# A change to a kernel

A Trainium2 kernel in Tile. Each change is traced through the code before it is run; then its result is given, and at the end why.

## The inputs

From the reference program:

~~~python
D_MODEL = 1024
BATCH = 1
SEQ = 512
DEPTH = 2
SSM_WIDTH = D_MODEL
MLSTM_WIDTH = D_MODEL
MIX_WIDTH = SSM_WIDTH + MLSTM_WIDTH
SSM_GROUP = 16
SSM_GROUPS = SSM_WIDTH // SSM_GROUP
SSM_STATE = 64
MLSTM_HEADS = 4
MLSTM_HEAD_DIM = MLSTM_WIDTH // MLSTM_HEADS
CONV_WIDTH = 4
MLSTM_CHUNK = 64
IN_COLS = 2 * SSM_WIDTH + 3 * MLSTM_WIDTH
EPS = 1e-6
kernel_name = "hybrid_s5_mlstm_parallel_heads"
_first_inputs = setup_inputs
_narrow_inputs = setup_inputs
~~~

The reference program's inputs, by name, type and shape:

~~~text
x: float32 [1, 512, 1024]
c: float32 [1, 1024]
norm_gain: float32 [2, 1024]
w_mod: float32 [2, 1024, 3072]
b_mod: float32 [2, 3072]
w_in: float32 [2, 1024, 5120]
ssm_lambda_re: float32 [2, 64, 64]
ssm_lambda_im: float32 [2, 64, 64]
ssm_log_dt: float32 [2, 64]
ssm_b_re: float32 [2, 64, 64, 16]
ssm_b_im: float32 [2, 64, 64, 16]
ssm_c_re: float32 [2, 64, 16, 64]
ssm_c_im: float32 [2, 64, 16, 64]
ssm_d: float32 [2, 1024]
ssm_w_glu: float32 [2, 1024, 1024]
ssm_b_glu: float32 [2, 1024]
ssm_out_gain: float32 [2, 1024]
m_conv_w: float32 [2, 4, 1024]
m_conv_b: float32 [2, 1024]
m_wq: float32 [2, 4, 256, 256]
m_wk: float32 [2, 4, 256, 256]
m_wv: float32 [2, 4, 256, 256]
m_w_gates: float32 [2, 3072, 8]
m_b_igate: float32 [2, 4]
m_b_fgate: float32 [2, 4]
m_norm_gain: float32 [2, 1024]
m_skip: float32 [2, 1024]
w_out: float32 [2, 2048, 1024]
final_gain: float32 [1024]
~~~

## The kernel

This version passes the check below. Parts that the changes do not touch are left out, as marked.

~~~python
import math
from contextlib import ExitStack
import concourse.bass as bass
import concourse.tile as tile
from concourse import mybir
from concourse._compat import with_exitstack
from concourse.masks import make_identity
F32 = mybir.dt.float32
F32R = mybir.dt.float32r
I32 = mybir.dt.int32
AF = mybir.ActivationFunctionType
ALU = mybir.AluOpType
PSUM = bass.MemoryType.PSUM
DRAM = bass.MemoryType.DRAM
P = 128
D = 1024
T = 512
KT = D // P
NL = 2
H = 4
DH = 256
G = 64
NS = 64
CG = 16
LCH = 8
NCH = T // LCH
EPS = 1e-6
_VEC = [("norm_gain", 8), ("b_mod", 24), ("b_glu", 8), ("out_gain", 8), ("conv_w", 32),
        ("conv_b", 8), ("m_gain", 8), ("skip", 8), ("final_gain", 8)]
VO = {}
_o = 0
for _n, _w in _VEC:
    VO[_n] = _o
    _o += _w
NV = _o
NM = 23
NW = 3
NY = 4
NSS = 11
@with_exitstack
def hybrid_trunk(ctx: ExitStack, tc: tile.TileContext, xT, c_col, vecs, w_mod, w_in, w_glu, w_out,
                 wqkv, wqkvT, wg, gb, s5p, s5b, s5c, s5d, outT, dbg=None):
    nc = tc.nc
    V, S, PE, GP, SY = nc.vector, nc.scalar, nc.tensor, nc.gpsimd, nc.sync
    const = ctx.enter_context(tc.tile_pool(name="const", bufs=1))
    mp = ctx.enter_context(tc.tile_pool(name="mp", bufs=NM))
    wp = ctx.enter_context(tc.tile_pool(name="wp", bufs=NW))
    yp = ctx.enter_context(tc.tile_pool(name="yp", bufs=NY))
    sp = ctx.enter_context(tc.tile_pool(name="sp", bufs=NSS))
    big = ctx.enter_context(tc.tile_pool(name="big", bufs=1))
    small = ctx.enter_context(tc.tile_pool(name="small", bufs=2))
    pp = ctx.enter_context(tc.tile_pool(name="pp", bufs=3, space=PSUM))
    pq = ctx.enter_context(tc.tile_pool(name="pq", bufs=4, space=PSUM))
    pg = ctx.enter_context(tc.tile_pool(name="pg", bufs=1, space=PSUM))
    dr = ctx.enter_context(tc.tile_pool(name="dr", bufs=1, space=DRAM))
    ctx.enter_context(tc.manual_schedule(engines={mybir.EngineType.SP, mybir.EngineType.PE}))
    ld = nc.sync.dma_start
    sto = nc.scalar.dma_start
    def mt(shape, dt=F32, name="m"):
        return mp.tile(shape, dt, tag="m", name=name)
    def wraw(shape, name):
        return wp.tile(shape, F32, tag="wr", name=name)
    def whl(shape, name):
        return (wp.tile(shape, F32R, tag="wh", name="wh_" + name),
                wp.tile(shape, F32R, tag="wl", name="wl_" + name))
    def sw_(shape, name):
        return sp.tile(shape, F32, tag="sw", bufs=3, name=name)
    def st_(shape, dt=F32, name="s"):
        return sp.tile(shape, dt, tag="s", name=name)
    def ptile(shape, name="q"):
        return pq.tile(shape, F32, tag="q", name=name)
    def r32(ap):
        return ap.bitcast(F32)
    def split(hi, lo, src, eng=None):
        S.activation(out=hi, in_=src, func=AF.Copy)
        (eng or V).tensor_tensor(out=lo, in0=src, in1=r32(hi), op=ALU.subtract)
    def rsqrt(out, x, shape):
        y = out
        V.tensor_scalar(out=y.bitcast(I32), in0=x.bitcast(I32), scalar1=-0.5,
                        scalar2=1597463007.0, op0=ALU.mult, op1=ALU.add)
        t = small.tile(shape, F32, tag="rs_t", name="rs_t")
        for _ in range(3):
            V.tensor_tensor(out=t, in0=y, in1=y, op=ALU.mult)
            V.scalar_tensor_tensor(out=t, in0=t, scalar=-0.5, in1=x, op0=ALU.mult, op1=ALU.mult)
            V.scalar_tensor_tensor(out=y, in0=t, scalar=1.5, in1=y, op0=ALU.add, op1=ALU.mult)
    ident = const.tile([P, P], F32, name="ident")
    make_identity(nc, ident)
    zeros = const.tile([P, T], F32, name="zeros")
    V.memset(zeros, 0.0)
    ones = const.tile([P, 2], F32, name="ones")
    V.memset(ones, 1.0)
    inv_d = const.tile([P, 1], F32, name="inv_d")
    V.memset(inv_d, 1.0 / D)
    sgn = const.tile([P, 1], F32, name="sgn")
    V.memset(sgn[0:64], -1.0)
    V.memset(sgn[64:128], 1.0)
    maskneg = const.tile([P, P], F32, name="maskneg")
    V.memset(maskneg, 0.0)
    GP.affine_select(out=maskneg, in_=maskneg, pattern=[[1, P]], base=0, channel_multiplier=-1,
                     compare_op=ALU.is_ge, fill=-1e30)
    onehot = const.tile([H, H, P], F32, name="onehot")
    V.tensor_copy(out=onehot, in_=ident[0:H, 0:H].unsqueeze(2).to_broadcast([H, H, P]))
    vec = const.tile([P, NL, NV], F32, name="vec")
    ld(out=vec, in_=vecs.rearrange("l p v -> p l v"))
    ccol = const.tile([P, KT], F32, name="ccol")
    ld(out=ccol, in_=c_col)
    gbt = const.tile([H, NL, 2], F32, name="gbt")
    ld(out=gbt, in_=gb.rearrange("l h t -> h l t"))
    spar = const.tile([P, NL, 3, G], F32, name="spar")
    ld(out=spar, in_=s5p.rearrange("l p t g -> p l t g"))
    def vcol(l, name, i):
        o = VO[name] + i
        return vec[:, l, o:o + 1]
    sc_t = const.tile([P, KT], F32, name="sc_t")
    S.activation(out=sc_t, in_=ccol, func=AF.Tanh, scale=0.5)
    silc = const.tile([P, KT], F32, name="silc")
    V.scalar_tensor_tensor(out=silc, in0=sc_t, scalar=1.0, in1=ccol, op0=ALU.add, op1=ALU.mult)
    V.tensor_scalar(out=silc, in0=silc, scalar1=0.5, scalar2=None, op0=ALU.mult)
    hb_glu = const.tile([P, NL, KT], F32, name="hb_glu")
    hskip = const.tile([P, NL, KT], F32, name="hskip")
    hgain = const.tile([P, NL, KT], F32, name="hgain")
    for dst, nm in ((hb_glu, "b_glu"), (hskip, "skip"), (hgain, "out_gain")):
        V.tensor_scalar(out=dst, in0=vec[:, :, VO[nm]:VO[nm] + KT], scalar1=0.5, scalar2=None,
                        op0=ALU.mult)
    Cp = [dr.tile([P, G, P], F32, name=f"Cp{l}") for l in range(NL)]
    K2 = [dr.tile([CG, G, 2 * LCH - 1, CG], F32, name=f"K2{l}") for l in range(NL)]
    Ud = [dr.tile([LCH, D, NCH], F32, name=f"Ud{l}") for l in range(NL)]
    Yd = [dr.tile([LCH, D, NCH], F32, name=f"Yd{l}") for l in range(NL)]
    Gd = [dr.tile([2, D, T], F32, name=f"Gd{l}") for l in range(NL)]
    X1 = dr.tile([D, T], F32, name="X1")
    a8r = const.tile([P, NL, 2, 32], F32, name="a8r")
    a8i = const.tile([P, NL, 2, 32], F32, name="a8i")
    def s5_params(l):
        cnt = [0]
        tmp = [mt([P, 16, G], name="part0"), st_([P, 8, G], name="part1")]
        def w_():
            cnt[0] += 1
            i = cnt[0] - 1
            return tmp[i // 16][:, i % 16]
        pw_ = mt([P, 2, G, 8], name="pw")
        tw = mt([P, 2, G, 8], name="tw")
        t0 = small.tile([P, 2, G], F32, tag="t0", name="t0")
        lre, lim, ldt = spar[:, l, 0], spar[:, l, 1], spar[:, l, 2]
        dt, mag, ph, n, sn, cs, ar, ai = (w_() for _ in range(8))
        S.activation(out=dt, in_=ldt, func=AF.Exp)
        V.tensor_tensor(out=mag, in0=lre, in1=dt, op=ALU.mult)
        S.activation(out=mag, in_=mag, func=AF.Exp)
        V.tensor_tensor(out=ph, in0=lim, in1=dt, op=ALU.mult)
        magic = 1.5 * 2.0 ** 23
        V.tensor_scalar(out=n, in0=ph, scalar1=1.0 / (2 * math.pi), scalar2=magic,
                        op0=ALU.mult, op1=ALU.add)
        V.tensor_scalar(out=n, in0=n, scalar1=magic, scalar2=None, op0=ALU.subtract)
# ... lines 153 to 157 left out
        V.tensor_scalar(out=ph, in0=ph, scalar1=0.5, scalar2=None, op0=ALU.mult)
        S.activation(out=cs, in_=ph, func=AF.Abs)
        V.tensor_scalar(out=cs, in0=cs, scalar1=-1.0, scalar2=math.pi / 2, op0=ALU.mult, op1=ALU.add)
        S.activation(out=sn, in_=ph, func=AF.Sin)
        S.activation(out=cs, in_=cs, func=AF.Sin)
        V.tensor_tensor(out=ai, in0=sn, in1=cs, op=ALU.mult)
        V.scalar_tensor_tensor(out=ai, in0=ai, scalar=2.0, in1=mag, op0=ALU.mult, op1=ALU.mult)
        V.tensor_tensor(out=sn, in0=sn, in1=sn, op=ALU.mult)
        V.tensor_scalar(out=sn, in0=sn, scalar1=-2.0, scalar2=1.0, op0=ALU.mult, op1=ALU.add)
        V.tensor_tensor(out=ar, in0=sn, in1=mag, op=ALU.mult)
# ... lines 168 to 170 left out
        V.tensor_copy(out=pr[:, :, 1], in_=ar)
        V.tensor_copy(out=pi[:, :, 1], in_=ai)
        u = st_([P, G, 8], name="pu")
        def cmul(orr, oi, xr, xi, yr, yi, uu):
            V.tensor_tensor(out=orr, in0=xr, in1=yr, op=ALU.mult)
            V.tensor_tensor(out=uu, in0=xi, in1=yi, op=ALU.mult)
            V.tensor_tensor(out=orr, in0=orr, in1=uu, op=ALU.subtract)
            V.tensor_tensor(out=oi, in0=xr, in1=yi, op=ALU.mult)
            V.tensor_tensor(out=uu, in0=xi, in1=yr, op=ALU.mult)
            V.tensor_tensor(out=oi, in0=oi, in1=uu, op=ALU.add)
# ... lines 181 to 196 left out
        V.tensor_tensor(out=den, in0=lre, in1=lre, op=ALU.mult)
        V.tensor_tensor(out=t, in0=lim, in1=lim, op=ALU.mult)
        V.tensor_tensor(out=den, in0=den, in1=t, op=ALU.add)
        V.reciprocal(out=den, in_=den)
        V.tensor_scalar(out=am, in0=ar, scalar1=-1.0, scalar2=None, op0=ALU.add)
        V.tensor_tensor(out=cr, in0=am, in1=lre, op=ALU.mult)
        V.tensor_tensor(out=t, in0=ai, in1=lim, op=ALU.mult)
        V.tensor_tensor(out=cr, in0=cr, in1=t, op=ALU.add)
        V.tensor_tensor(out=cr, in0=cr, in1=den, op=ALU.mult)
        V.tensor_tensor(out=ci, in0=ai, in1=lre, op=ALU.mult)
        V.tensor_tensor(out=t, in0=am, in1=lim, op=ALU.mult)
        V.tensor_tensor(out=ci, in0=ci, in1=t, op=ALU.subtract)
        V.tensor_tensor(out=ci, in0=ci, in1=den, op=ALU.mult)
        wr, wi = st_([P, G, 8], name="wr"), st_([P, G, 8], name="wi")
        def arrange(o1, o2, xr, xi):
            V.tensor_copy(out=o1[0:64], in_=xr[0:64])
            V.tensor_scalar(out=o1[64:128], in0=xi[64:128], scalar1=-1.0, scalar2=None, op0=ALU.mult)
            V.tensor_scalar(out=o2[0:64], in0=xi[0:64], scalar1=-1.0, scalar2=None, op0=ALU.mult)
            V.tensor_scalar(out=o2[64:128], in0=xr[64:128], scalar1=-1.0, scalar2=None, op0=ALU.mult)
# ... lines 216 to 218 left out
        shp = [P, G, 8]
        cmul(wr, wi, pr, pi, c1r.unsqueeze(2).to_broadcast(shp), c1i.unsqueeze(2).to_broadcast(shp), u)
        arrange(tw[:, 0], tw[:, 1], wr, wi)
        V.tensor_scalar(out=pi, in0=pi, scalar1=sgn, scalar2=None, op0=ALU.mult)
        return pw_, t0, tw
    def zero_k2(l):
        z = zeros[0:CG, 0:(LCH - 1) * CG]
        sto(out=K2[l][:, :, 0:LCH - 1, :].rearrange("c g k d -> c g (k d)"),
                     in_=z.unsqueeze(1).to_broadcast([CG, G, (LCH - 1) * CG]))
    GB = 8
    def s5_in_prep(l, pw_, t0, bws):
        kt = mt([P, G, CG], name="kt")
        for b in range(G // GB):
            gs = slice(b * GB, b * GB + GB)
            bt_in = st_([P, 2, GB, CG], name="bt_in")
            ld(out=bt_in, in_=s5b[l, :, :, gs, :])
            ct_in = st_([P, 2, GB, CG], name="ct_in")
            ld(out=ct_in, in_=s5c[l, :, :, gs, :])
            shp = [P, GB, LCH, CG]
            bt = mt(shp, name="bt")
            bu = mt(shp, name="bu")
            V.tensor_tensor(out=bt, in0=pw_[:, 0, gs, :].unsqueeze(3).to_broadcast(shp),
                            in1=bt_in[:, 0].unsqueeze(2).to_broadcast(shp), op=ALU.mult)
            V.tensor_tensor(out=bu, in0=pw_[:, 1, gs, :].unsqueeze(3).to_broadcast(shp),
                            in1=bt_in[:, 1].unsqueeze(2).to_broadcast(shp), op=ALU.mult)
            V.tensor_tensor(out=bt, in0=bt, in1=bu, op=ALU.add)
            c0 = small.tile([P, GB, CG], F32, tag="c0", name="c0")
            c0u = small.tile([P, GB, CG], F32, tag="c0u", name="c0u")
            shc = [P, GB, CG]
            V.tensor_tensor(out=c0, in0=t0[:, 0, gs].unsqueeze(2).to_broadcast(shc), in1=ct_in[:, 0], op=ALU.mult)
            V.tensor_tensor(out=c0u, in0=t0[:, 1, gs].unsqueeze(2).to_broadcast(shc), in1=ct_in[:, 1], op=ALU.mult)
            V.tensor_tensor(out=c0, in0=c0, in1=c0u, op=ALU.add)
            kps = ptile([P, GB, CG], "kps")
            for g in range(GB):
                PE.matmul(kps[:, g, :], lhsT=bt[:, g].rearrange("p k c -> p (k c)"),
                          rhs=c0[:, g, :], start=True, stop=True)
            S.activation(out=kt[:, gs, :], in_=kps, func=AF.Copy)
            bp = mt([P, GB, P], name="bp")
            for hf in range(2):
                tp = ptile([P, 4, P], "tp")
                for g in range(4):
                    PE.transpose(tp[:, g, :], bt[:, 4 * hf + g].rearrange("p k c -> p (k c)"), ident)
                S.activation(out=bp[:, 4 * hf:4 * hf + 4, :], in_=tp, func=AF.Copy)
            bws.append(bp)
            if b == G // GB - 1:
                dd = small.tile([CG, G], F32, tag="dd", name="dd")
                ld(out=dd, in_=s5d[l])
                ddg = mt([CG, G, CG], name="ddg")
                V.tensor_tensor(out=ddg, in0=dd.unsqueeze(2).to_broadcast([CG, G, CG]),
                                in1=ident[0:CG, 0:CG].unsqueeze(1).to_broadcast([CG, G, CG]), op=ALU.mult)
                V.tensor_tensor(out=kt[0:CG], in0=kt[0:CG], in1=ddg, op=ALU.add)
                for tau in range(LCH):
                    sto(out=K2[l][:, :, LCH - 1 + tau, :], in_=kt[tau * CG:(tau + 1) * CG])
            yield
    def s5_out_prep(l, tw):
        for b in range(G // GB):
            gs = slice(b * GB, b * GB + GB)
            ct_in = st_([P, 2, GB, CG], name="ct_in2")
            ld(out=ct_in, in_=s5c[l, :, :, gs, :])
            shp = [P, GB, LCH, CG]
            cw = yp.tile(shp, F32, tag="y", name="cp")
            cu = yp.tile(shp, F32, tag="y", name="cu")
            GP.tensor_tensor(out=cw, in0=tw[:, 0, gs, :].unsqueeze(3).to_broadcast(shp),
                             in1=ct_in[:, 0].unsqueeze(2).to_broadcast(shp), op=ALU.mult)
            GP.tensor_tensor(out=cu, in0=tw[:, 1, gs, :].unsqueeze(3).to_broadcast(shp),
                             in1=ct_in[:, 1].unsqueeze(2).to_broadcast(shp), op=ALU.mult)
            GP.tensor_tensor(out=cw, in0=cw, in1=cu, op=ALU.add)
            sto(out=Cp[l][:, gs, :], in_=cw.rearrange("p g k c -> p g (k c)"))
            yield
    def s5_out_w(l, b):
        gs = slice(b * GB, b * GB + GB)
        cw = mt([P, GB, P], name="cw")
        ld(out=cw, in_=Cp[l][:, gs, :])
        dw = mt([P, GB, P], name="dw")
        for u in range(LCH):
            ld(out=dw[u * CG:(u + 1) * CG],
               in_=K2[l][:, gs, u:u + LCH, :].rearrange("c g k d -> c g (k d)"))
        return cw, dw
    modc = const.tile([P, NL, 24], F32, name="modc")
    def mod_part(l, part):
        acc = mt([P, D], name="macc")
        for k in range(KT):
            wt = wraw([P, D], "wmod")
            ld(out=wt, in_=w_mod[l, k * P:(k + 1) * P, part * D:(part + 1) * D])
            if k == 0:
                V.tensor_scalar(out=acc, in0=wt, scalar1=silc[:, 0:1], scalar2=None, op0=ALU.mult)
            else:
                V.scalar_tensor_tensor(out=acc, in0=wt, scalar=silc[:, k:k + 1], in1=acc,
                                       op0=ALU.mult, op1=ALU.add)
            if k == KT - 1:
                ps = ptile([P, KT], "mps")
                for m in range(KT):
                    PE.matmul(ps[:, m:m + 1], lhsT=acc[:, m * P:(m + 1) * P], rhs=ones[:, 0:1],
                              start=True, stop=True)
                o = VO["b_mod"] + part * KT
                V.tensor_tensor(out=modc[:, l, part * KT:(part + 1) * KT], in0=ps, in1=vec[:, l, o:o + KT],
                                op=ALU.add)
                if part == 1:
                    g = VO["norm_gain"]
                    V.scalar_tensor_tensor(out=modc[:, l, 8:16], in0=modc[:, l, 8:16], scalar=1.0,
                                           in1=vec[:, l, g:g + 8], op0=ALU.add, op1=ALU.mult)
            yield
    def rstd_rows(acc, eps, mul=1.0):
        ss = ptile([P, 4], "ss")
        for j in range(4):
            PE.matmul(ss[:, j:j + 1], lhsT=acc[:, j * P:(j + 1) * P], rhs=inv_d, start=True, stop=True)
        xs = small.tile([P, 4], F32, tag="ss_x", name="ss_x")
        V.tensor_scalar(out=xs, in0=ss, scalar1=eps, scalar2=None, op0=ALU.add)
        rs = small.tile([P, 4], F32, tag="ss_r", name="ss_r")
        rsqrt(rs, xs, [P, 4])
        row = ptile([P, T], "row")
        for j in range(4):
            PE.matmul(row[:, j * P:(j + 1) * P], lhsT=rs[:, j:j + 1].to_broadcast([P, P]), rhs=ident,
                      start=True, stop=True)
        return row
    def sumsq(acc, x, first):
        if first:
            S.activation(out=acc, in_=x, func=AF.Square)
        else:
            q = st_([P, T], name="sq")
            S.activation(out=q, in_=x, func=AF.Square)
            GP.tensor_tensor(out=acc, in0=acc, in1=q, op=ALU.add)
    def load_w(src, name):
        raw = wraw([P, KT, P], name="wr_" + name)
        ld(out=raw, in_=src.rearrange("(k p) n -> p k n", p=P))
        hi, lo = whl([P, KT, P], name)
        split(hi, lo, raw, GP)
        return hi, lo
    def mm3(ps, w, a, first, last):
        PE.matmul(ps, lhsT=w[0], rhs=a[0], start=first, stop=False)
        PE.matmul(ps, lhsT=w[0], rhs=a[1], start=False, stop=False)
        PE.matmul(ps, lhsT=w[1], rhs=a[0], start=False, stop=last)
    def proj(ps, w, acts, first=True, last=True):
        for k in range(KT):
            mm3(ps, (w[0][:, k, :], w[1][:, k, :]), acts[k], first and k == 0, last and k == KT - 1)
    def pair_tiles(dt, name):
        return [mt([P, 2, T], dt, name=f"{name}{i}") for i in range(4)]
    def acts_of(hi, lo):
        return [(hi[k // 2][:, k % 2, :], lo[k // 2][:, k % 2, :]) for k in range(KT)]
    def step(gen, n=1):
        if gen is not None:
            for _ in range(n):
                next(gen, None)
    def chain(*gens):
        for g in gens:
            yield from g
    x_t = big.tile([P, KT, T], F32, tag="big", name="x")
    ld(out=x_t, in_=xT.rearrange("(k p) n -> p k n", p=P))
    step(chain(mod_part(0, 1), mod_part(0, 0)), 99)
    mods = chain(mod_part(0, 2), mod_part(1, 1), mod_part(1, 0), mod_part(1, 2))
    acc0 = st_([P, T], name="acc_x")
    for k in range(KT):
        sumsq(acc0, x_t[:, k, :], k == 0)
    xrow = rstd_rows(acc0, EPS)
    for l in range(NL):
        zero_k2(l)
    par = [None] * NL
    bws = [[] for _ in range(NL)]
    preps = [None] * NL
    outps = [None] * NL
    def start_prep(l):
        par[l] = s5_params(l)
        preps[l] = s5_in_prep(l, par[l][0], par[l][1], bws[l])
        outps[l] = s5_out_prep(l, par[l][2])
    for l in range(NL):
        hh = pair_tiles(F32R, "hh")
        hl = pair_tiles(F32R, "hl")
        for i in range(4):
            for j in range(2):
                k = 2 * i + j
                V.tensor_tensor(out=x_t[:, k], in0=x_t[:, k], in1=xrow, op=ALU.mult)
                V.tensor_scalar(out=x_t[:, k], in0=x_t[:, k], scalar1=modc[:, l, 8 + k:9 + k],
                                scalar2=modc[:, l, k:k + 1], op0=ALU.mult, op1=ALU.add)
                split(hh[i][:, j], hl[i][:, j], x_t[:, k], GP if k % 2 else V)
        hact = acts_of(hh, hl)
        if l == 0:
            start_prep(0)
        def ssm_in_unit(m):
            w = load_w(w_in[l, :, m * P:(m + 1) * P], "si")
            ps = pp.tile([P, T], F32, tag="p", name="ps_si")
            proj(ps, w, hact)
            ut = st_([P, LCH, NCH], name="ut")
            S.activation(out=ut, in_=ps.rearrange("p (n s) -> p s n", s=LCH), func=AF.Copy)
            sto(out=Ud[l][:, m * P:(m + 1) * P, :].rearrange("s c n -> c s n"), in_=ut)
        xms = [None] * H
        xc = [mt([P, 2, T], F32, name=f"xc{h}") for h in range(H)]
        vf = [None] * H
        def min_unit(m):
            h, j = divmod(m, 2)
            if j == 0:
                xms[h] = mt([P, 2, T], name="xm")
            w = load_w(w_in[l, :, 2 * D + m * P:2 * D + (m + 1) * P], "mi")
            ps = pp.tile([P, T], F32, tag="p", name="ps_mi")
            proj(ps, w, hact)
            xm = xms[h]
            S.activation(out=xm[:, j], in_=ps, func=AF.Copy)
            cv = st_([P, T], name="cv")
            V.tensor_scalar(out=cv, in0=xm[:, j], scalar1=vcol(l, "conv_w", 3 * 8 + m),
                            scalar2=vcol(l, "conv_b", m), op0=ALU.mult, op1=ALU.add)
            for tap in range(3):
                sh = 3 - tap
                V.scalar_tensor_tensor(out=cv[:, sh:], in0=xm[:, j, 0:T - sh],
                                       scalar=vcol(l, "conv_w", tap * 8 + m), in1=cv[:, sh:],
                                       op0=ALU.mult, op1=ALU.add)
            th = st_([P, T], name="cth")
            S.activation(out=th, in_=cv, func=AF.Tanh, scale=0.5)
            V.scalar_tensor_tensor(out=xc[h][:, j], in0=th, scalar=1.0, in1=cv, op0=ALU.add, op1=ALU.mult)
        gm = pg.tile([P, 16, 8], F32, tag="g", name="gm")
        gw = {}
        def fold_unit(h):
            if h == 0:
                gw["t"] = mt([P, 24, 8], name="wgt")
                ld(out=gw["t"], in_=wg[l])
                V.tensor_scalar(out=gw["t"][:, 8:16], in0=gw["t"][:, 8:16], scalar1=1.0 / 16, scalar2=None,
                                op0=ALU.mult)
            wgt = gw["t"]
            wT = []
            for t3 in range(3):
                t_ = sw_([P, 2, DH], "wT")
                ld(out=t_, in_=wqkvT[l, t3, h].rearrange("(e p) d -> p e d", p=P))
                wT.append(t_)
            for dtl in range(2):
                ds_ = slice(dtl * P, (dtl + 1) * P)
                for n in range(4):
                    ti, e = divmod(n, 2)
                    PE.matmul(gm[:, 2 * h + dtl, :], lhsT=wT[ti][:, e, ds_],
                              rhs=wgt[:, ti * 8 + 2 * h + e, :], start=n == 0, stop=n == 3)
                for e in range(2):
                    PE.matmul(gm[:, 8 + 2 * h + dtl, :], lhsT=wT[2][:, e, ds_],
                              rhs=wgt[:, 16 + 2 * h + e, :], start=e == 0, stop=e == 1)
            if h == H - 1:
                gmf = small.tile([P, 16, 8], F32, tag="gmf", name="gmf")
                V.tensor_scalar(out=gmf[:, 0:8], in0=gm[:, 0:8], scalar1=0.5, scalar2=None, op0=ALU.mult)
                V.tensor_copy(out=gmf[:, 8:16], in_=gm[:, 8:16])
                gl = [mt([P, 8, P], F32R, name=f"gl{i}") for i in range(2)]
                gw["gl"] = gl
                for i in range(2):
                    for j in range(2):
                        V.tensor_copy(out=gl[i][:, 4 * j:4 * j + 4], in_=zeros.rearrange("p (a b) -> p a b", a=4))
                    src = gmf[:, 8 * i:8 * i + 8]
                    for j in range(2):
                        V.tensor_copy(out=gl[i][:, :, 32 * j:32 * j + 4], in_=src[:, :, 4 * j:4 * j + 4])
                        V.tensor_tensor(out=gl[i][:, :, 64 + 32 * j:68 + 32 * j], in0=src[:, :, 4 * j:4 * j + 4],
                                        in1=r32(gl[i][:, :, 32 * j:32 * j + 4]), op=ALU.subtract)
                gw["ps"] = pg.tile([P, T], F32, tag="g", name="gps")
        def gate_mm(h, s_, hi, lo):
            for j in range(2):
                for t_, ap in enumerate((hi, lo)):
                    PE.matmul(gw["ps"], lhsT=gw["gl"][1 - s_][:, 2 * h + j, :], rhs=ap[:, j, :],
                              start=(h == 0 and s_ == 0 and j == 0 and t_ == 0),
                              stop=(h == 3 and s_ == 1 and j == 1 and t_ == 1))
# ... lines 470 to 496 left out
        def ub_load():
            for b in range(4):
                u = yp.tile([P, 16, NCH], F32, tag="y", name="ub")
                for tau in range(LCH):
                    ld(out=u[tau * CG:(tau + 1) * CG],
                       in_=Ud[l][LCH - 1 - tau, b * 256:(b + 1) * 256, :].rearrange("(g c) n -> c g n", c=CG))
                ub.append(u)
        def v5_unit(b):
            if b == 0:
                s5["st"] = big.tile([P, NCH, 2, 32], F32, tag="big", name="st")
                V.memset(s5["st"][:, 0], 0.0)
            st = s5["st"]
            vps = ptile([P, GB, NCH], "vps")
            for g in range(GB):
                gg = b * GB + g
                PE.matmul(vps[:, g, :], lhsT=bws[l][b][:, g, :], rhs=ub[gg // 16][:, gg % 16, :],
                          start=True, stop=True)
            g2, p0 = divmod(b * GB, 32)
            for r in range(2):
                S.activation(out=st[64 * g2:64 * g2 + 64, 1:NCH, r, p0:p0 + GB],
                             in_=vps[64 * r:64 * r + 64, :, 0:NCH - 1].rearrange("p g n -> p n g"),
                             func=AF.Copy)
        def scan_gen():
            st = s5["st"]
            for n in range(1, NCH):
                ta = small.tile([P, 2, 32], F32, tag="sc_a", name="sc_a")
                tb = small.tile([P, 2, 32], F32, tag="sc_b", name="sc_b")
                V.tensor_tensor(out=ta, in0=a8r[:, l], in1=st[:, n - 1], op=ALU.mult)
                V.tensor_tensor(out=tb, in0=a8i[:, l], in1=st[:, n - 1, ::-1, :], op=ALU.mult)
                V.tensor_tensor(out=ta, in0=ta, in1=st[:, n], op=ALU.add)
                V.tensor_tensor(out=st[:, n], in0=ta, in1=tb, op=ALU.add)
                yield
        yts = {}
        def y5_unit(b8):
# ... lines 531 to 546 left out
            for g in range(GB):
                PE.matmul(yps[:, g, :], lhsT=dw[:, g, :], rhs=ub[b][:, hf * GB + g, :],
                          start=True, stop=False)
                PE.matmul(yps[:, g, :], lhsT=cw[:, g, :], rhs=sc[:, g, :], start=False, stop=True)
            q = st_([P, GB, NCH], name="gq")
            S.activation(out=q, in_=yps, func=AF.Square)
            V.scalar_tensor_tensor(out=q, in0=q, scalar=1.0 / 0.044715, in1=yps, op0=ALU.add, op1=ALU.mult)
            S.activation(out=q, in_=q, func=AF.Tanh, scale=math.sqrt(2 / math.pi) * 0.044715)
            V.scalar_tensor_tensor(out=yt[:, hf * GB:(hf + 1) * GB, :], in0=q, scalar=1.0, in1=yps,
                                   op0=ALU.add, op1=ALU.mult)
            if hf == 1:
                for j in range(LCH):
                    sto(out=Yd[l][j, b * 256:(b + 1) * 256, :].rearrange("(g c) n -> c g n", c=CG),
                        in_=yt[j * CG:(j + 1) * CG])
        def gate_unit(which, m):
            o = (4 * D, D)[which]
            w = load_w(w_in[l, :, o + m * P:o + (m + 1) * P], "ga")
            ps = pp.tile([P, T], F32, tag="p", name="ps_ga")
            proj(ps, w, hact)
            th = st_([P, T], name="gath")
            S.activation(out=th, in_=ps, func=AF.Tanh, scale=0.5)
            V.scalar_tensor_tensor(out=th, in0=th, scalar=1.0, in1=ps, op0=ALU.add, op1=ALU.mult)
            sto(out=Gd[l][which, m * P:(m + 1) * P, :], in_=th)
        sgo = [None] * H
        wos = {}
        def o_unit(u):
            h, t2 = divmod(u, 2)
            if t2 == 0:
                sgo[h] = mt([P, 4, DH], name="sgo")
                wo = []
                for kh2 in range(2):
                    raw = wraw([P, 4, DH], "wr_o")
                    ld(out=raw, in_=w_in[l, kh2 * 512:(kh2 + 1) * 512,
                                         3 * D + h * DH:3 * D + (h + 1) * DH]
                       .rearrange("(k p) n -> p k n", p=P))
                    whi, wlo = whl([P, 4, DH], "o")
                    split(whi, wlo, raw, GP)
                    wo.append((whi, wlo))
                wos[h] = wo
            wo = wos[h]
            ps = pp.tile([P, 2, DH], F32, tag="p", name="ps_o")
            for tt in range(2):
                i = 2 * t2 + tt
                ts = slice(i * P, (i + 1) * P)
                for k in range(KT):
                    a = (hact[k][0][:, ts], hact[k][1][:, ts])
                    b_ = (wo[k // 4][0][:, k % 4, :], wo[k // 4][1][:, k % 4, :])
                    mm3(ps[:, tt, :], a, b_, k == 0, k == KT - 1)
            S.activation(out=sgo[h][:, 2 * t2:2 * t2 + 2, :], in_=ps, func=AF.Tanh, scale=0.5)
        rows = {}
        def gate_rows():
            gps = gw["ps"]
            def row(name):
                return st_([H, T], name="row_" + name)
# ... lines 601 to 615 left out
        def gate_cols():
            cps = ptile([P, 2, 4, H], "cps")
            for q_, src in enumerate((rows["gi"], rows["mm"])):
                for j in range(4):
                    PE.transpose(cps[:, q_, j, :], src[:, j * P:(j + 1) * P], ident[0:H, 0:H])
            rcol = small.tile([P, 4, H], F32, tag="rcol", name="rcol")
            V.tensor_copy(out=rcol, in_=cps[:, 0])
            ecol = small.tile([P, 4, H], F32, tag="ecol", name="ecol")
            S.activation(out=ecol, in_=cps[:, 1], func=AF.Exp, scale=-1.0)
            rows.update(rcol=rcol, ecol=ecol)
        hd = [dict() for _ in range(H)]
        def qk_unit(h):
            xch = yp.tile([P, 2, T], F32R, tag="y", name="xch2")
            xcl = yp.tile([P, 2, T], F32R, tag="y", name="xcl2")
# ... lines 630 to 653 left out
        def s_unit(h):
# ... lines 655 to 658 left out
            pa_h = wp.tile([P, 1024], F32R, tag="wh", name="pa_h")
            pa_l = wp.tile([P, 1024], F32R, tag="wl", name="pa_l")
# ... lines 661 to 688 left out
        def pv_unit(h):
# ... lines 690 to 692 left out
            mv = small.tile([P, 4, 2], F32, tag="mv", name="mv")
            rc = small.tile([P, 4], F32, tag="rc", name="rc")
            for j in range(4):
# ... lines 696 to 703 left out
                bs = small.tile([P, 6], F32, tag="bs", name="bs")
# ... lines 705 to 708 left out
            var = small.tile([P, 4], F32, tag="var", name="var")
# ... lines 710 to 712 left out
            rs = small.tile([P, 4], F32, tag="ln_r", name="ln_r")
# ... lines 714 to 740 left out
        def y_load():
            for i in range(4):
                y2[i] = yp.tile([P, 2, LCH, NCH], F32, tag="y", name="y2")
                yh[i] = mt([P, 2, T], F32R, name="yh")
                yl[i] = mt([P, 2, T], F32R, name="yl")
                for e in range(2):
                    ld(out=y2[i][:, e], in_=Yd[l][:, (2 * i + e) * P:(2 * i + e + 1) * P, :].rearrange("j c n -> c j n"))
                for e in range(2):
                    split(yh[i][:, e].rearrange("p (n j) -> p n j", j=LCH),
                          yl[i][:, e].rearrange("p (n j) -> p n j", j=LCH),
                          y2[i][:, e].rearrange("p j n -> p n j"))
            gy["act"] = acts_of(yh, yl)
            gy["acc"] = st_([P, T], name="acc_y")
        def glu_unit(m):
            w = load_w(w_glu[l, :, m * P:(m + 1) * P], "gl")
            ps = pp.tile([P, T], F32, tag="p", name="ps_gl")
            proj(ps, w, gy["act"])
            th = st_([P, T], name="gth")
            S.activation(out=th, in_=ps, func=AF.Tanh, scale=0.25, bias=hb_glu[:, l, m:m + 1])
            yv = y2[m // 2][:, m % 2].rearrange("p j n -> p n j")
            V.scalar_tensor_tensor(out=yv, in0=th.rearrange("p (n j) -> p n j", j=LCH), scalar=1.0, in1=yv,
                                   op0=ALU.add, op1=ALU.mult)
            accy = gy["acc"]
            if m == 0:
                S.activation(out=accy.rearrange("p (n j) -> p n j", j=LCH), in_=yv, func=AF.Square)
            else:
                q = st_([P, T], name="sq")
                S.activation(out=q.rearrange("p (n j) -> p n j", j=LCH), in_=yv, func=AF.Square)
                GP.tensor_tensor(out=accy, in0=accy, in1=q, op=ALU.add)
        sh_ = [None] * 4
        sl_ = [None] * 4
        def s_gate(yrow):
            for i in range(4):
                sh_[i] = mt([P, 2, T], F32R, name="sh")
                sl_[i] = mt([P, 2, T], F32R, name="sl")
                for e in range(2):
                    m = 2 * i + e
                    gt = st_([P, T], name="gt_s")
                    ld(out=gt, in_=Gd[l][1, m * P:(m + 1) * P, :])
                    yv = y2[i][:, e].rearrange("p j n -> p n j")
                    V.scalar_tensor_tensor(out=gt.rearrange("p (n j) -> p n j", j=LCH),
                                           in0=gt.rearrange("p (n j) -> p n j", j=LCH),
                                           scalar=hgain[:, l, m:m + 1], in1=yv, op0=ALU.mult, op1=ALU.mult)
                    V.tensor_tensor(out=gt, in0=gt, in1=yrow, op=ALU.mult)
                    split(sh_[i][:, e], sl_[i][:, e], gt, GP if e else V)
        for m in range(KT):
            ssm_in_unit(m)
            if l == 0 or m < 4:
                step(preps[l], 1)
            if l == 0:
                step(outps[0], 1)
        min_unit(0)
        ub_load()
        min_unit(1)
        for m in range(2, 6):
            min_unit(m)
            v5_unit(2 * (m - 2))
            v5_unit(2 * (m - 2) + 1)
            fold_unit(m - 2)
        min_unit(6)
# ... lines 801 to 803 left out
        scan = scan_gen()
        step(scan, 8)
        gate_unit(1, 0)
        step(scan, 8)
        v_unit(2)
        step(scan, 8)
# ... lines 810 to 853 left out
        nx = big.tile([P, KT, T], F32, tag="big", name="nx")
        accx = st_([P, T], name="acc_x")
        xsrc = xT if l == 0 else X1
        mact = acts_of(mh, ml)
        ops_ = {}
        def out_m(m):
            ops_[m] = pp.tile([P, T], F32, tag="p", name="ps_out")
            wm = load_w(w_out[l, D:2 * D, m * P:(m + 1) * P], "om")
            proj(ops_[m], wm, mact, True, False)
        def out_s(m):
            ws = load_w(w_out[l, 0:D, m * P:(m + 1) * P], "os")
            ps = ops_.pop(m)
            proj(ps, ws, acts_of(sh_, sl_), False, True)
            xo = st_([P, T], name="xo")
            ld(out=xo, in_=xsrc[m * P:(m + 1) * P, :])
            V.scalar_tensor_tensor(out=nx[:, m], in0=ps, scalar=modc[:, l, 16 + m:17 + m], in1=xo,
                                   op0=ALU.mult, op1=ALU.add)
            if l + 1 < NL:
                sto(out=X1[m * P:(m + 1) * P, :], in_=nx[:, m])
            sumsq(accx, nx[:, m], m == 0)
        out_m(0)
        yrow_ps = rstd_rows(gy["acc"], 16 * EPS)
        yrow = st_([P, T], name="yrow")
        S.activation(out=yrow, in_=yrow_ps, func=AF.Copy)
        s_gate(yrow)
        out_m(1)
        out_m(2)
        for m in range(KT):
            out_s(m)
            if m + 3 < KT:
                out_m(m + 3)
            if l + 1 < NL:
                if m == 0:
                    start_prep(l + 1)
                elif m >= 4:
                    step(preps[l + 1])
                step(outps[l + 1])
        xrow = rstd_rows(accx, EPS)
        x_t = nx
    for k in range(KT):
        o = VO["final_gain"] + k
        V.scalar_tensor_tensor(out=x_t[:, k], in0=x_t[:, k], scalar=vec[:, 0, o:o + 1], in1=xrow,
                               op0=ALU.mult, op1=ALU.mult)
        sto(out=outT[k * P:(k + 1) * P], in_=x_t[:, k])
def _layout(inputs):
    import numpy as np
    f = {k: np.asarray(v) for k, v in inputs.items()}
    def cols(a):
        return np.swapaxes(a.reshape(a.shape[0], -1, P), 1, 2)
    def dup(a):
        t = np.swapaxes(a, 1, 2)
        return np.concatenate([t, t], axis=1)
    cw = f["m_conv_w"].reshape(NL, -1)
# ... lines 907 to 915 left out
    s5c = np.stack([np.concatenate([cr, cr], 1), np.concatenate([ci, ci], 1)], axis=2)
# ... lines 917 to 934 left out
_INS = ["xT", "c_col", "vecs", "w_mod", "w_in", "w_glu", "w_out", "wqkv", "wqkvT", "wg", "gb",
        "s5p", "s5b", "s5c", "s5d"]
def kernel(**inputs):
# ... lines 938 to 944 left out
    for name in _INS:
        a = np.ascontiguousarray(laid[name])
        arrays[f"in_{name}_dram"] = a
        args.append(nc.dram_tensor(f"in_{name}_dram", a.shape, mybir.dt.from_np(a.dtype),
                                   kind="ExternalInput").ap())
    args.append(nc.dram_tensor("out_0_dram", (D, T), F32, kind="ExternalOutput").ap())
# ... lines 951 to 955 left out
~~~

## The check

Each version is built for the chip and then run in the instruction-level simulator with its race detector on. The run must end, and the outputs must be finite and agree with the reference within bounds. A version can fail by a data race, a semaphore race, a deadlock, NaN or inf, wrong values, a read of memory that it has not written, or a refusal by the build. The simulator fills memory that was never written with NaN and refuses most reads of bytes that still belong to an earlier tile. Tile gives a tile its slot at its first write; tiles of one tag take their slots in the order in which the code first writes them, while other ready work may be reordered; a deadlock over slots is found when the kernel is built.

## Change 1, to the kernel above

~~~diff
--- before.py
+++ after.py
@@ -37,6 +37,8 @@
 NW = 3
 NY = 4
 NSS = 11
+NSTART = 6
+LA = 2
 @with_exitstack
 def hybrid_trunk(ctx: ExitStack, tc: tile.TileContext, xT, c_col, vecs, w_mod, w_in, w_glu, w_out,
                  wqkv, wqkvT, wg, gb, s5p, s5b, s5c, s5d, outT, dbg=None):
@@ -130,6 +132,7 @@
     X1 = dr.tile([D, T], F32, name="X1")
     a8r = const.tile([P, NL, 2, 32], F32, name="a8r")
     a8i = const.tile([P, NL, 2, 32], F32, name="a8i")
+    hh = hl = None
     def s5_params(l):
         cnt = [0]
         tmp = [mt([P, 16, G], name="part0"), st_([P, 8, G], name="part1")]
@@ -272,18 +275,20 @@
             yield
     def s5_out_prep(l, tw):
         for b in range(G // GB):
-            gs = slice(b * GB, b * GB + GB)
             ct_in = st_([P, 2, GB, CG], name="ct_in2")
-            ld(out=ct_in, in_=s5c[l, :, :, gs, :])
-            shp = [P, GB, LCH, CG]
-            cw = yp.tile(shp, F32, tag="y", name="cp")
-            cu = yp.tile(shp, F32, tag="y", name="cu")
-            GP.tensor_tensor(out=cw, in0=tw[:, 0, gs, :].unsqueeze(3).to_broadcast(shp),
-                             in1=ct_in[:, 0].unsqueeze(2).to_broadcast(shp), op=ALU.mult)
-            GP.tensor_tensor(out=cu, in0=tw[:, 1, gs, :].unsqueeze(3).to_broadcast(shp),
-                             in1=ct_in[:, 1].unsqueeze(2).to_broadcast(shp), op=ALU.mult)
-            GP.tensor_tensor(out=cw, in0=cw, in1=cu, op=ALU.add)
-            sto(out=Cp[l][:, gs, :], in_=cw.rearrange("p g k c -> p g (k c)"))
+            ld(out=ct_in, in_=s5c[l, :, :, b * GB:(b + 1) * GB, :])
+            for hf in range(2):
+                o = slice(hf * GB // 2, (hf + 1) * GB // 2)
+                gs = slice(b * GB + hf * GB // 2, b * GB + (hf + 1) * GB // 2)
+                shp = [P, GB // 2, LCH, CG]
+                cw = st_(shp, name="cp")
+                cu = st_(shp, name="cu")
+                GP.tensor_tensor(out=cw, in0=tw[:, 0, gs, :].unsqueeze(3).to_broadcast(shp),
+                                 in1=ct_in[:, 0, o].unsqueeze(2).to_broadcast(shp), op=ALU.mult)
+                GP.tensor_tensor(out=cu, in0=tw[:, 1, gs, :].unsqueeze(3).to_broadcast(shp),
+                                 in1=ct_in[:, 1, o].unsqueeze(2).to_broadcast(shp), op=ALU.mult)
+                GP.tensor_tensor(out=cw, in0=cw, in1=cu, op=ALU.add)
+                sto(out=Cp[l][:, gs, :], in_=cw.rearrange("p g k c -> p g (k c)"))
             yield
     def s5_out_w(l, b):
         gs = slice(b * GB, b * GB + GB)
@@ -338,12 +343,49 @@
             q = st_([P, T], name="sq")
             S.activation(out=q, in_=x, func=AF.Square)
             GP.tensor_tensor(out=acc, in0=acc, in1=q, op=ALU.add)
-    def load_w(src, name):
-        raw = wraw([P, KT, P], name="wr_" + name)
-        ld(out=raw, in_=src.rearrange("(k p) n -> p k n", p=P))
-        hi, lo = whl([P, KT, P], name)
-        split(hi, lo, raw, GP)
-        return hi, lo
+    def w_src(l, key):
+        kind, m = key[0], key[1]
+        c = slice(m * P, (m + 1) * P)
+        if kind == "in":
+            return w_in[l, :, c].rearrange("(k p) n -> p k n", p=P)
+        if kind == "gl":
+            return w_glu[l, :, c].rearrange("(k p) n -> p k n", p=P)
+        if kind == "om":
+            return w_out[l, D:2 * D, c].rearrange("(k p) n -> p k n", p=P)
+        if kind == "os":
+            return w_out[l, 0:D, c].rearrange("(k p) n -> p k n", p=P)
+        h, kh = divmod(m, 2)
+        return w_in[l, kh * 512:(kh + 1) * 512, 3 * D + h * DH:3 * D + (h + 1) * DH] \
+            .rearrange("(k p) n -> p k n", p=P)
+    plan = []
+    for l in range(NL):
+        ks = [("in", m) for m in range(NSTART if l == 0 else 0, KT)]
+        ks += [("in", 2 * KT + m) for m in range(KT)]
+        ks += [("in", KT + m) for m in range(KT)] + [("in", 4 * KT + m) for m in range(KT)]
+        ks += [("o", u) for u in range(8)]
+        ks += [("gl", m) for m in range(KT)]
+        ks += [("om", 0), ("om", 1), ("om", 2), ("os", 0)]
+        for m in range(1, KT):
+            ks += [("os", m)] + ([("om", m + 2)] if m + 2 < KT else [])
+        plan += [(l, k) for k in ks]
+    wq = {"used": 0, "made": 0}
+    ready = {}
+    def prefetch():
+        while wq["made"] < len(plan) and wq["made"] - wq["used"] < LA:
+            l, key = plan[wq["made"]]
+            wq["made"] += 1
+            shape = [P, 4, DH] if key[0] == "o" else [P, KT, P]
+            raw = wraw(shape, name="wr_" + key[0])
+            ld(out=raw, in_=w_src(l, key))
+            hi, lo = whl(shape, key[0])
+            split(hi, lo, raw, GP)
+            ready[(l, key)] = (hi, lo)
+    def weight(l, *key):
+        assert plan[wq["used"]] == (l, key), (plan[wq["used"]], l, key)
+        prefetch()
+        wq["used"] += 1
+        prefetch()
+        return ready.pop((l, key))
     def mm3(ps, w, a, first, last):
         PE.matmul(ps, lhsT=w[0], rhs=a[0], start=first, stop=False)
         PE.matmul(ps, lhsT=w[0], rhs=a[1], start=False, stop=False)
@@ -363,15 +405,13 @@
         for g in gens:
             yield from g
     x_t = big.tile([P, KT, T], F32, tag="big", name="x")
-    ld(out=x_t, in_=xT.rearrange("(k p) n -> p k n", p=P))
-    step(chain(mod_part(0, 1), mod_part(0, 0)), 99)
+    for k in range(KT):
+        ld(out=x_t[:, k], in_=xT[k * P:(k + 1) * P])
     mods = chain(mod_part(0, 2), mod_part(1, 1), mod_part(1, 0), mod_part(1, 2))
     acc0 = st_([P, T], name="acc_x")
     for k in range(KT):
         sumsq(acc0, x_t[:, k, :], k == 0)
     xrow = rstd_rows(acc0, EPS)
-    for l in range(NL):
-        zero_k2(l)
     par = [None] * NL
     bws = [[] for _ in range(NL)]
     preps = [None] * NL
@@ -380,26 +420,73 @@
         par[l] = s5_params(l)
         preps[l] = s5_in_prep(l, par[l][0], par[l][1], bws[l])
         outps[l] = s5_out_prep(l, par[l][2])
+    def scale_x():
+        for k in range(KT):
+            V.tensor_tensor(out=x_t[:, k], in0=x_t[:, k], in1=xrow, op=ALU.mult)
+    def h_tile(l, k):
+        S.activation(out=x_t[:, k], in_=x_t[:, k], func=AF.Identity, scale=modc[:, l, 8 + k:9 + k],
+                     bias=modc[:, l, k:k + 1])
+        split(hh[k // 2][:, k % 2], hl[k // 2][:, k % 2], x_t[:, k], GP if k % 2 else V)
+    def u_store(l, m, ps):
+        ut = st_([P, LCH, NCH], name="ut")
+        S.activation(out=ut, in_=ps.rearrange("p (n s) -> p s n", s=LCH), func=AF.Copy)
+        sto(out=Ud[l][:, m * P:(m + 1) * P, :].rearrange("s c n -> c s n"), in_=ut)
+    hh = pair_tiles(F32R, "hh")
+    hl = pair_tiles(F32R, "hl")
+    scale_x()
+    ps0 = [pp.tile([P, T], F32, tag="p", name="ps_si") if m < 3 else ptile([P, T], "ps_si2")
+           for m in range(NSTART)]
+    for k in range(KT):
+        acc = st_([P, 2, P], name="macc0")
+        for k4 in range(2):
+            wt = mt([P, 4, 2, P], name="wmod0")
+            for part in range(2):
+                ld(out=wt[:, :, part],
+                   in_=w_mod[0, k4 * 512:(k4 + 1) * 512, part * D + k * P:part * D + (k + 1) * P]
+                   .rearrange("(k p) n -> p k n", p=P))
+            for j in range(4):
+                sc = silc[:, 4 * k4 + j:4 * k4 + j + 1]
+                if k4 == 0 and j == 0:
+                    V.tensor_scalar(out=acc, in0=wt[:, j], scalar1=sc, scalar2=None, op0=ALU.mult)
+                else:
+                    V.scalar_tensor_tensor(out=acc, in0=wt[:, j], scalar=sc, in1=acc, op0=ALU.mult, op1=ALU.add)
+        raw = wraw([P, NSTART * P], "wr_0")
+        ld(out=raw, in_=w_in[0, k * P:(k + 1) * P, 0:NSTART * P])
+        whi, wlo = whl([P, NSTART * P], "0")
+        split(whi, wlo, raw, GP)
+        mps = pg.tile([P, 2], F32, tag="g", name="mps0")
+        for part in range(2):
+            PE.matmul(mps[:, part:part + 1], lhsT=acc[:, part], rhs=ones[:, 0:1], start=True, stop=True)
+        o, g = VO["b_mod"], VO["norm_gain"] + k
+        V.tensor_tensor(out=modc[:, 0, k:k + 1], in0=mps[:, 0:1], in1=vec[:, 0, o + k:o + k + 1], op=ALU.add)
+        V.scalar_tensor_tensor(out=modc[:, 0, 8 + k:9 + k], in0=mps[:, 1:2], scalar=1.0,
+                               in1=vec[:, 0, o + 8 + k:o + 9 + k], op0=ALU.add, op1=ALU.add)
+        V.tensor_tensor(out=modc[:, 0, 8 + k:9 + k], in0=modc[:, 0, 8 + k:9 + k], in1=vec[:, 0, g:g + 1],
+                        op=ALU.mult)
+        h_tile(0, k)
+        a = (hh[k // 2][:, k % 2], hl[k // 2][:, k % 2])
+        for m in range(NSTART):
+            ms = slice(m * P, (m + 1) * P)
+            mm3(ps0[m], (whi[:, ms], wlo[:, ms]), a, k == 0, k == KT - 1)
+    for m in range(NSTART):
+        u_store(0, m, ps0[m])
     for l in range(NL):
-        hh = pair_tiles(F32R, "hh")
-        hl = pair_tiles(F32R, "hl")
-        for i in range(4):
-            for j in range(2):
-                k = 2 * i + j
-                V.tensor_tensor(out=x_t[:, k], in0=x_t[:, k], in1=xrow, op=ALU.mult)
-                V.tensor_scalar(out=x_t[:, k], in0=x_t[:, k], scalar1=modc[:, l, 8 + k:9 + k],
-                                scalar2=modc[:, l, k:k + 1], op0=ALU.mult, op1=ALU.add)
-                split(hh[i][:, j], hl[i][:, j], x_t[:, k], GP if k % 2 else V)
+        if l > 0:
+            hh = pair_tiles(F32R, "hh")
+            hl = pair_tiles(F32R, "hl")
+            scale_x()
+            for k in range(KT):
+                h_tile(l, k)
         hact = acts_of(hh, hl)
         if l == 0:
             start_prep(0)
+            for l2 in range(NL):
+                zero_k2(l2)
         def ssm_in_unit(m):
-            w = load_w(w_in[l, :, m * P:(m + 1) * P], "si")
+            w = weight(l, "in", m)
             ps = pp.tile([P, T], F32, tag="p", name="ps_si")
             proj(ps, w, hact)
-            ut = st_([P, LCH, NCH], name="ut")
-            S.activation(out=ut, in_=ps.rearrange("p (n s) -> p s n", s=LCH), func=AF.Copy)
-            sto(out=Ud[l][:, m * P:(m + 1) * P, :].rearrange("s c n -> c s n"), in_=ut)
+            u_store(l, m, ps)
         xms = [None] * H
         xc = [mt([P, 2, T], F32, name=f"xc{h}") for h in range(H)]
         vf = [None] * H
@@ -407,7 +494,7 @@
             h, j = divmod(m, 2)
             if j == 0:
                 xms[h] = mt([P, 2, T], name="xm")
-            w = load_w(w_in[l, :, 2 * D + m * P:2 * D + (m + 1) * P], "mi")
+            w = weight(l, "in", 2 * KT + m)
             ps = pp.tile([P, T], F32, tag="p", name="ps_mi")
             proj(ps, w, hact)
             xm = xms[h]
@@ -559,8 +646,7 @@
                     sto(out=Yd[l][j, b * 256:(b + 1) * 256, :].rearrange("(g c) n -> c g n", c=CG),
                         in_=yt[j * CG:(j + 1) * CG])
         def gate_unit(which, m):
-            o = (4 * D, D)[which]
-            w = load_w(w_in[l, :, o + m * P:o + (m + 1) * P], "ga")
+            w = weight(l, "in", (4, 1)[which] * KT + m)
             ps = pp.tile([P, T], F32, tag="p", name="ps_ga")
             proj(ps, w, hact)
             th = st_([P, T], name="gath")
@@ -573,16 +659,7 @@
             h, t2 = divmod(u, 2)
             if t2 == 0:
                 sgo[h] = mt([P, 4, DH], name="sgo")
-                wo = []
-                for kh2 in range(2):
-                    raw = wraw([P, 4, DH], "wr_o")
-                    ld(out=raw, in_=w_in[l, kh2 * 512:(kh2 + 1) * 512,
-                                         3 * D + h * DH:3 * D + (h + 1) * DH]
-                       .rearrange("(k p) n -> p k n", p=P))
-                    whi, wlo = whl([P, 4, DH], "o")
-                    split(whi, wlo, raw, GP)
-                    wo.append((whi, wlo))
-                wos[h] = wo
+                wos[h] = [weight(l, "o", 2 * h), weight(l, "o", 2 * h + 1)]
             wo = wos[h]
             ps = pp.tile([P, 2, DH], F32, tag="p", name="ps_o")
             for tt in range(2):
@@ -752,7 +829,7 @@
             gy["act"] = acts_of(yh, yl)
             gy["acc"] = st_([P, T], name="acc_y")
         def glu_unit(m):
-            w = load_w(w_glu[l, :, m * P:(m + 1) * P], "gl")
+            w = weight(l, "gl", m)
             ps = pp.tile([P, T], F32, tag="p", name="ps_gl")
             proj(ps, w, gy["act"])
             th = st_([P, T], name="gth")
@@ -783,17 +860,17 @@
                                            scalar=hgain[:, l, m:m + 1], in1=yv, op0=ALU.mult, op1=ALU.mult)
                     V.tensor_tensor(out=gt, in0=gt, in1=yrow, op=ALU.mult)
                     split(sh_[i][:, e], sl_[i][:, e], gt, GP if e else V)
-        for m in range(KT):
+        for m in range(NSTART if l == 0 else 0, KT):
             ssm_in_unit(m)
-            if l == 0 or m < 4:
-                step(preps[l], 1)
-            if l == 0:
-                step(outps[0], 1)
+            step(preps[l], 2 if l == 0 else 1)
+            step(outps[l], 1)
         min_unit(0)
         ub_load()
         min_unit(1)
         for m in range(2, 6):
             min_unit(m)
+            step(preps[l], 1)
+            step(outps[l], 2)
             v5_unit(2 * (m - 2))
             v5_unit(2 * (m - 2) + 1)
             fold_unit(m - 2)
@@ -858,10 +935,10 @@
         ops_ = {}
         def out_m(m):
             ops_[m] = pp.tile([P, T], F32, tag="p", name="ps_out")
-            wm = load_w(w_out[l, D:2 * D, m * P:(m + 1) * P], "om")
+            wm = weight(l, "om", m)
             proj(ops_[m], wm, mact, True, False)
         def out_s(m):
-            ws = load_w(w_out[l, 0:D, m * P:(m + 1) * P], "os")
+            ws = weight(l, "os", m)
             ps = ops_.pop(m)
             proj(ps, ws, acts_of(sh_, sl_), False, True)
             xo = st_([P, T], name="xo")
@@ -878,14 +955,16 @@
         s_gate(yrow)
         out_m(1)
         out_m(2)
-        for m in range(KT):
-            out_s(m)
-            if m + 3 < KT:
-                out_m(m + 3)
+        out_s(0)
+        for m in range(1, KT + 1):
+            if m < KT:
+                out_s(m)
+                if m + 2 < KT:
+                    out_m(m + 2)
             if l + 1 < NL:
-                if m == 0:
+                if m == 1:
                     start_prep(l + 1)
-                elif m >= 4:
+                elif m >= 5:
                     step(preps[l + 1])
                 step(outps[l + 1])
         xrow = rstd_rows(accx, EPS)
~~~

### Trace

1. Hunks in order.
   - `NSTART = 6` and `LA = 2` are new. `hh = hl = None` is set early, for closures.
   - `s5_out_prep` works in half batches; `cw` and `cu` move from tag `y` to tag `s`.
   - `load_w` becomes `w_src`, `plan`, `prefetch` and `weight` on tags `wr`, `wh`, `wl`.
   - `x_t` is loaded in eight DMAs. The two up-front `mod_part` runs go. `zero_k2` moves after `start_prep(0)`.
   - A k-outer start block uses six PSUM accumulators, `wmod0` (tag `m`), `macc0` (`s`) and `mps0` (`g`). `h_tile`, `scale_x` and `u_store` are new.
   - The unit functions call `weight`. The layer loop steps `preps` and `outps` at other places. The output loop order shifts by one.

2. Half batches. For hf=0, `o` is 0:4; for hf=1 it is 4:8. With b=7, hf=1, `gs` is 60:64. The tile `[P, 4, 8, 16]` has 512 floats, 2 KiB, equal to `part1` with `[P, 8, G]`, so tag `s` does not grow. The halves tile all 64 groups of `Cp`, and `ct_in[:, 0, o]` matches the shape `[P, 4, 16]`. GpSimd reads and writes only SBUF here.

3. Names. `h_tile` reads `hh` and `hl` from the enclosing function. They are assigned by `pair_tiles` before the first call, and again for l=1 before `h_tile(1, k)`. In `prefetch`, `l, key = ...` is local. Module-level style loops over `l` end before the layer loop rebinds it. Every printed use of `load_w` is replaced; the left-out bodies cannot be checked.

4. Modulation start. Does the per-column form give the old `modc`? `wt[:, j]` holds rows `k4*512 + j*128 + p` and uses `silc` column `4*k4+j`, the pairing `mod_part` had. Part 0 gives the shift, part 1 the scale. For part 1 the result is (mps + 1 + b) and then times gain; `mod_part` formed (mps + b), added 1, multiplied by gain. The bias columns are `o + k` and `o + 8 + k`. At k=7 these are 7 and 15 of the 24, correct. `h_tile(0, k)` reads only column k and 8+k, written just above it.

5. `h_tile` on ScalarE: `Identity` with pointer scale and bias computes scale * x + bias, which is what the Trainium skill's ScalarE page gives for an ACTIVATE. Both pointers are `[P, 1]` fp32 SBUF slices. It follows `scale_x`, which multiplies all eight slices by `xrow`, and `sumsq` read `x_t` earlier, so the overwrite is a tracked dependency.

6. PSUM. Pools `pp` 3, `pq` 4, `pg` 1 make eight banks. `ps0` takes three `p` and three `q`. `xrow` held one `q` slot, but its readers in `scale_x` precede every write to `ps0`, so the fourth is not even needed. Each accumulator has its own bank: start at k=0, then no start flag until the stop at k=7, so interleaving six groups cannot clear another group's bits. `mps0` makes two single matmuls with start in one bank; the second clears bits and not data (the Trainium skill, PSUM page), and neither column accumulates afterwards. Its single slot is freed by the VectorE reads of the same k.

7. Start weights: `raw` is `[P, 768]`, under the 1024 floats of tag `wr`. At k=3, `wh` needs the slot of k=0, freed by its 18 matmuls, which wait on nothing later. `u_store` for m 0 to 5 and `ssm_in_unit` 6 and 7 fill `Ud` before `ub_load`.

8. Plan order. The first call is `weight(0, "in", 6)`, and `plan[0]` is `(0, ("in", 6))`. Next come 7, then 16 to 23 for `min_unit`, then 8 and up, matching the printed `gate_unit(1, 0)`. Output: plan gives om0, om1, om2, os0, os1, om3, os2, om4, up to os5, om7, os6, os7. The code calls `out_m(0)`, `out_m(1)`, `out_m(2)`, `out_s(0)`, then for m=1 `out_s(1)`, `out_m(3)`; m=5 gives os5, om7; m=6 and 7 only os. They agree, and `p` never has more than three open tiles. The order in lines 810 to 853 is left out, so the gate, o and glu part of the assertion cannot be confirmed.

9. Prep timing at l=0. Steps of `preps`: 2 at m=6, 2 at m=7, then one at each of m=2..5, in total 8. `v5_unit` at m=2 needs `bws` 0 and 1 (five exist), at m=5 needs 6 and 7 (eight exist). `outps` makes 1+1+2+2+2, reaching 8 at m=4. For l=1: `preps` steps at output m=5..8, then four more in the first `ssm_in_unit` trips. `outps[1]` steps at m=1..8. Extra `next(gen, None)` calls do nothing.

10. Tag `m`, 23 slots. Could the delayed prep exhaust it? After the ssm units: hh/hl 8, pw, tw, kt, four bp make 15. `min_unit(0)` adds xm and xc: 17. m=2 adds two: 19; the fifth prep adds bt and bu, peak 21, and ends at 20 with bp. `v5_unit` frees two, wgt adds one: 19. m=3: peak 21, then 18. m=4: xm and xc 20, peak 22, then 21 and, with two freed, 19. From there pw, tw and kt also end. The peak of 22 fits in 23.

11. Output phase: `out_m(7)` is now at m=5, the same trip as the first `preps[1]` step, so mh and ml are again finished before bt and bu are wanted. `start_prep(1)` at m=1 meets the same 16 live activation tiles as it met at m=0.

12. Tag `wh`, three slots. Weight i is in use while i+1 and i+2 are made, three in all. With an o pair, the second `weight` call creates tile 2h+3 as a fourth. Does this block? Its split waits for tile 2h, freed by the matmuls of `o_unit(2h+1)`, and these do not need tile 2h+3. Its `raw` load takes a `wr` slot, so the SP queue moves on. The pair alone is safe.

13. Two prefetched weights are always held, so one slot remains for `pa_h`. One such tile at a time fits. A second `pa_h` before the first is consumed, or an `s_unit` between the two `o_unit`s of one head, would wait for a PE instruction later in the manual order. Lines 661 to 688 and 810 to 853, which decide it, are left out. The printed lines show no such sequence.

14. `zero_k2` writes slices 0 to 6 of `K2`, the taps write 7 to 14: disjoint, and both precede `s5_out_w` reads in code. In layer 0 tag `y` now has only later users, so `ub_load` gets its four slots more easily.

15. Weighing: arithmetic, plan order and PSUM use agree wherever printed. The riskiest access is the prefetched `wh` tile beside `pa_h`. What supports it is `wq["made"] - wq["used"] < LA`, which leaves one of three slots, with the unseen unit order as remaining doubt. The forecast is a pass, with a slot deadlock found by the build as the main alternative.

Verdict before the run: it passes the check (chance of passing: 70 in 100).

### Result

The version passed the check.

## Why change 1 passed

A near version deadlocked:

~~~text
DeadlockException: Deadlock detected!
Tile cu_1170 (needed by I-1172, InstTensorTensor from kernel.py::286) is waiting for a slot of tag 'y' of pool 'yp' (bufs=4); all of that tag's slots are held by cp_1169, ub_1022, ub_1031, ub_1040.
If the tiles on a line above must be live at the same time, raise bufs= for their tag or give some of them another tag.
  line 1028, in kernel: with _tile.TileContext(nc) as tc:
~~~

From that version to this one:

~~~diff
--- before.py
+++ after.py
@@ -276,16 +276,18 @@
     def s5_out_prep(l, tw):
         for b in range(G // GB):
-            gs = slice(b * GB, b * GB + GB)
             ct_in = st_([P, 2, GB, CG], name="ct_in2")
-            ld(out=ct_in, in_=s5c[l, :, :, gs, :])
-            shp = [P, GB, LCH, CG]
-            cw = yp.tile(shp, F32, tag="y", name="cp")
-            cu = yp.tile(shp, F32, tag="y", name="cu")
-            GP.tensor_tensor(out=cw, in0=tw[:, 0, gs, :].unsqueeze(3).to_broadcast(shp),
-                             in1=ct_in[:, 0].unsqueeze(2).to_broadcast(shp), op=ALU.mult)
-            GP.tensor_tensor(out=cu, in0=tw[:, 1, gs, :].unsqueeze(3).to_broadcast(shp),
-                             in1=ct_in[:, 1].unsqueeze(2).to_broadcast(shp), op=ALU.mult)
-            GP.tensor_tensor(out=cw, in0=cw, in1=cu, op=ALU.add)
-            sto(out=Cp[l][:, gs, :], in_=cw.rearrange("p g k c -> p g (k c)"))
+            ld(out=ct_in, in_=s5c[l, :, :, b * GB:(b + 1) * GB, :])
+            for hf in range(2):
+                o = slice(hf * GB // 2, (hf + 1) * GB // 2)
+                gs = slice(b * GB + hf * GB // 2, b * GB + (hf + 1) * GB // 2)
+                shp = [P, GB // 2, LCH, CG]
+                cw = st_(shp, name="cp")
+                cu = st_(shp, name="cu")
+                GP.tensor_tensor(out=cw, in0=tw[:, 0, gs, :].unsqueeze(3).to_broadcast(shp),
+                                 in1=ct_in[:, 0, o].unsqueeze(2).to_broadcast(shp), op=ALU.mult)
+                GP.tensor_tensor(out=cu, in0=tw[:, 1, gs, :].unsqueeze(3).to_broadcast(shp),
+                                 in1=ct_in[:, 1, o].unsqueeze(2).to_broadcast(shp), op=ALU.mult)
+                GP.tensor_tensor(out=cw, in0=cw, in1=cu, op=ALU.add)
+                sto(out=Cp[l][:, gs, :], in_=cw.rearrange("p g k c -> p g (k c)"))
             yield
     def s5_out_w(l, b):
@@ -869,5 +871,5 @@
             min_unit(m)
             step(preps[l], 1)
-            step(outps[l], 1)
+            step(outps[l], 2)
             v5_unit(2 * (m - 2))
             v5_unit(2 * (m - 2) + 1)
~~~

The easiest place to break was tag `y`, with `NY = 4`. This change spreads the batches of `s5_out_prep` past `ub_load()`. In layer 0 two steps come before it, and the rest follow inside `for m in range(2, 6)`. `ub_load` first-writes four `ub` tiles of tag `y`, and `y5_unit` still reads them later through `rhs=ub[b][:, hf * GB + g, :]`. A batch that also needs two `y` tiles at once (`cw` and `cu`) then competes with them.

The near version did that. Its message shows `cu_1170` waiting while `cp_1169` and three `ub` tiles hold all four slots. `cp_1169` cannot be freed before `cu` is written, because the add reads both. The message does not show where the remaining `ub` tile stood.

What keeps this version right is `cw = st_(shp, name="cp")` and `cu = st_(shp, name="cu")`. They draw on tag `s` (`NSS = 11`), and each pair ends with its store. The half batch `[P, GB // 2, LCH, CG]` is 512 floats, 2 KiB, the size of the largest printed `s` tiles such as `part1`, so the tag does not grow.

With `step(outps[l], 2)` the layer 0 batches number 1+1+2+2+2 = 8 by m=4. One step per trip would give six at the printed calls.

The slot rule comes from the check's text and the message. In the original all eight batches preceded `ub_load()`, which protected the same lines there.

On a chip. No chip run of this version is shown, and a pass in the simulator leaves that open.

The trace in hindsight. No single step decided it. Steps 2 and 14 came closest: step 2 saw the move to tag `s` and its 2 KiB size. Step 14 said only that `ub_load` "gets its four slots more easily", without seeing that batches issued after `ub_load` would have had no two `y` slots. Step 9 counted the eight batches correctly but did not join them to the tag.



Steps 8 and 13 rested on left-out lines. The pass settles that the `plan` assertion holds in the unseen order and that `pa_h` and `pa_l` cause no slot deadlock beside two prefetched weights. It also settles that tag `m` suffices at 23 slots, as step 10 counted. The trace named no definite fault, only doubts, among them those over the `plan` order and tag `wh`.

To carry over. When a generator's steps are moved past the point where long-lived tiles fill a tag, check that the generator's own tiles do not draw on that tag, and that the tag they move to keeps its slot size.
